# A change to a kernel

A Trainium2 kernel in raw Bass. Each change is traced through the code before it is run; then its result is given, and at the end why.

## The inputs

From the reference program:

~~~python
D_MODEL = 1024
BATCH = 1
SEQ = 256
DEPTH = 2
N_MIXERS = 2
D_FF = 2816
HG_HEADS = 8
HG_KEY = D_MODEL // HG_HEADS
HG_VAL = D_MODEL // HG_HEADS
HG_CHUNK = 64
FOX_HEADS = 16
FOX_HEAD_DIM = D_MODEL // FOX_HEADS
Q_BLOCK = 128
N_HG_LAYERS = (DEPTH + 1) // 2
N_FOX_LAYERS = DEPTH // 2
EPS = 1e-6
MASK_VALUE = -1e30
MIN_GATE = 1e-30
DEPTH_2 = 1
CHUNK = 64
SB_HEADS = 8
SB_HEAD_DIM = 64
SB_WIDTH = SB_HEADS * SB_HEAD_DIM
DA_HEADS = 4
DA_HEAD_DIM = 64
DA_V_DIM = 2 * DA_HEAD_DIM
DA_QK_WIDTH = DA_HEADS * 2 * DA_HEAD_DIM
DA_V_WIDTH = DA_HEADS * DA_V_DIM
N_SUB = 3
NEG = -1e30
IN_SIZES = (SB_WIDTH, SB_WIDTH, SB_WIDTH, DA_QK_WIDTH, DA_QK_WIDTH, DA_V_WIDTH, D_MODEL, D_MODEL)
IN_WIDTH = sum(IN_SIZES)
IN_SPLITS = tuple(int(v) for v in np.cumsum(IN_SIZES)[:-1])
_drawn_inputs = setup_inputs
def setup_inputs(seed=0):
    out = dict(first_inputs(seed))
    for name, value in second_inputs(seed + 1).items():
        if name != "x":
            out[name + "_2"] = value
    return out
def setup_inputs(seed=0):
    import zlib
    import numpy as np
    out = dict(_drawn_inputs(seed))
    spreads = {}
    factors = {'fox_q_norm_g': 7.245,
     'fox_k_norm_g': 8.0,
     'b_ada_2': 4.715,
     'da_lambda_q1_2': 40.574,
     'da_lambda_k1_2': 64.0,
     'da_lambda_q2_2': 2.96,
     'da_subln_2': 12.908}
    for name, (base, spread) in spreads.items():
        noise = np.random.default_rng([zlib.crc32(name.encode()), seed]).standard_normal(out[name].shape)
        drawn = base * np.exp(spread * noise) if base else spread * noise
        out[name] = __import__('jax').numpy.asarray(drawn.astype(out[name].dtype))
    for name, factor in factors.items():
        out[name] = (out[name] * factor).astype(out[name].dtype)
    return out
~~~

## The kernel

This version passes the check below. Parts that the changes do not touch are left out, as marked.

~~~python
import math
from contextlib import ExitStack
import numpy as np
import concourse.bass as bass
import concourse.mybir as mybir
from concourse.alu_op_type import AluOpType as ALU
F32 = mybir.dt.float32
F32R = mybir.dt.float32r
U8 = mybir.dt.uint8
ACT = mybir.ActivationFunctionType
AX_X = mybir.AxisListType.X
P = 128
T = 256
TILES = T // P
D = 1024
KD = D // P
F = 2816
FC = 256
NF = F // FC
COLS = 512
# ... lines 21 to 24 left out
HG_H = 8
# ... lines 26 to 39 left out
TM_IN = 5120
UP_BANK, HT_BANK, SMALL_BANK = 4, 6, 7
# ... lines 42 to 71 left out
    def __init__(self, kind, chunks, filled, seen, name, turned=None, norm=None):
        self.kind, self.chunks, self.filled = kind, chunks, tuple(filled)
        self.ffn, self.kept = seen["ffn"], seen["kept"]
        self.result = seen["result"]
        self.name, self.turned, self.norm = name, turned, norm
def plan():
    filled, stages = [0] * SLOTS, []
# ... lines 79 to 90 left out
        if kind in ("ffn", "out"):
# ... lines 92 to 108 left out
        self.engine, self.sem, self.n = engine, sem, 0
# ... lines 110 to 119 left out
def build(nc, a, out):
# ... lines 121 to 123 left out
    with ctx:
# ... lines 125 to 152 left out
        ps = ctx.enter_context(nc.psum_tensor("ps", [P, 8, COLS], F32))
# ... lines 154 to 182 left out
        xn = region(0, TILES, D)
# ... lines 184 to 199 left out
        def hg_kept(c, t):
            to, at = (hg_z, hg_qrow, hg_v)[c // 2], COLS * (c % 2)
            return to[:, t, at:at + COLS]
# ... lines 203 to 214 left out
        fx_qk = [region(2048 * half, TILES, D) for half in range(2)]
# ... lines 216 to 221 left out
        tm_p = region(0, TILES, TM_IN)
# ... lines 223 to 248 left out
        actT_hi_ready, actT_ready = sem("actT_hi_ready"), sem("actT_ready")
# ... lines 250 to 254 left out
        proj0_done = sem("proj0_done")
        kept0, kept1 = sem("kept0"), sem("kept1")
# ... lines 257 to 298 left out
        def acc(half, t):
            return ps[:, HALF * t + half, :]
# ... lines 301 to 303 left out
        def result_done(engine, st, t):
            if t == 0:
                engine.wait_ge(result0_done, st.result + 1)
            else:
                engine.wait_ge(split_used[3], st.filled[3] + (2 if st.kind == "ffn" else 1))
# ... lines 309 to 312 left out
        following = {id(st): nxt for st, nxt in zip(stages, stages[1:] + [None])}
# ... lines 314 to 317 left out
        def _(sp):
# ... lines 319 to 349 left out
            for st in stages:
                if st.kind == "ffn":
# ... lines 352 to 361 left out
                    down_weights(st, NF - 1, 3, 1)
                elif st.kind == "branch":
# ... lines 364 to 370 left out
                else:
# ... lines 372 to 375 left out
                    elif st.chunks > 2:
# ... lines 377 to 383 left out
        def _(pool):
# ... lines 385 to 387 left out
            pool.wait_ge(hT_turned, NF + 1)
# ... lines 389 to 428 left out
        def _(pe):
# ... lines 430 to 433 left out
            def turn_tile(st, src, t):
                pe.wait_ge(src_ready, 2 * st.turned + t + 1)
                for k in range(KD):
                    last = nc.tensor.transpose(ps[:, 2 * t + k // 4, (k % 4) * P:(k % 4 + 1) * P],
                                               src[:, t, k * P:(k + 1) * P], ident)
                    if k % 4 == 3:
                        last.then_inc(turned, 1)
            def turn_next(st, t):
                nxt = following[id(st)]
                if nxt is not None and nxt.norm is not None:
                    turn_tile(nxt, xn, t)
            def tile_product(st, to, b, t, between=None):
                tok = slice(t * P, (t + 1) * P)
                for k in range(KD):
                    s, w = 2 * b + k // 4, slice((k % 4) * COLS, (k % 4 + 1) * COLS)
                    if k == KD - 2 and between is not None:
                        between()
                    if k % 4 == 0:
                        pe.wait_ge(actT_ready, 4 * st.turned + 2 * t + k // 4 + 1)
                        pe.wait_ge(lo_ready[s], st.filled[s] + 1)
                    last = three(to, actT_hi[:, k, tok], actT_lo[:, k, tok], w_hi[:, s, w], w_lo[:, s, w],
                                 k == 0, k == KD - 1)
                    if k % 4 == 3 and t == TILES - 1:
                        last.then_inc(split_used[s], 1)
                return last
            def rounded_first(st, to, t, between=None):
                tok = slice(t * P, (t + 1) * P)
                for s in range(2):
                    pe.wait_ge(actT_hi_ready, 4 * st.turned + 2 * t + s + 1)
                    pe.wait_ge(lo_ready[s], st.filled[s] + 1)
                    for kk in range(4):
                        k, w = 4 * s + kk, slice(kk * COLS, (kk + 1) * COLS)
# ... lines 466 to 471 stand in the diff
                    for kk in range(4):
                        k, w = 4 * s + kk, slice(kk * COLS, (kk + 1) * COLS)
                        last = nc.tensor.matmul(to, actT_lo[:, k, tok], w_hi[:, s, w], start=False, stop=k == KD - 1,
                                                skip_group_check=True)
                    if t == TILES - 1:
# ... lines 477 to 488 stand in the diff
                if st.norm >= 6:
                    if st.norm == 7:
# ... lines 491 to 497 left out
            def ffn(st):
                filled, n = st.filled, st.ffn * NF
                def up(c, s):
                    slot, fills = (1, filled[1] + c) if s else first_slot(st, c)
                    pe.wait_ge(lo_ready[slot], fills + 1)
                    for t in range(TILES):
                        if s == 0:
                            pe.wait_ge(hidden_ready, 2 * (n + c) - 1 + t)
                        for kk in range(4):
# ... lines 507 to 509 left out
                            last = three(ps[:, UP_BANK + t, :], actT_hi[:, k, tok], actT_lo[:, k, tok],
# ... lines 511 to 527 left out
                def down(c, start):
                    pe.wait_ge(hT_ready, st.ffn * (NF - 1) + c + 1)
# ... lines 530 to 534 left out
                def down_half(s, f, t, start=False, stop=False, hi=hT_hi, lo=hT_lo, at=0):
                    tok = slice((t - at) * P, (t - at + 1) * P)
                    for half in range(HALF):
                        w = slice(f * D + half * COLS, f * D + (half + 1) * COLS)
                        last = three(acc(half, t), hi[:, f, tok], lo[:, f, tok], w_hi[:, s, w], w_lo[:, s, w], start, stop)
# ... lines 540 to 542 left out
                first_chunk(st, [ps[:, UP_BANK + t, :] for t in range(TILES)], up0_done)
# ... lines 544 to 551 left out
                with pe.Fori(2, NF - 1) as c:
                    up(c, 0)
                    turn_hidden(c - 1)
                    up(c, 1)
                    down(c - 1, False)
# ... lines 557 to 562 stand in the diff
                pe.wait_ge(lo_ready[3], filled[3] + 2)
                for t in range(TILES):
                    for f in range(2):
                        last = down_half(2, f, t)
                    if t == 0:
                        turn_hidden_tile(NF - 1, 1)
                    else:
# ... lines 570 to 579 stand in the diff
                filled = st.filled
                if not (isinstance(i, int) and i == 0):
                    pe.wait_ge(kept0, st.kept + 2 * i + b - 1)
                    pe.wait_ge(kept1, st.kept + 2 * i + b - 1)
                for s in (2 * b, 2 * b + 1):
                    pe.wait_ge(lo_ready[s], filled[s] + i + 1)
                    for t in range(TILES):
                        tok = slice(t * P, (t + 1) * P)
                        for kk in range(4):
                            k = 4 * (s % 2) + kk
                            w = slice(kk * COLS, (kk + 1) * COLS)
                            last = three(acc(b, t), actT_hi[:, k, tok], actT_lo[:, k, tok],
                                         w_hi[:, s, w], w_lo[:, s, w], k == 0, k == KD - 1)
                        if s % 2 and t == 0:
                            last.then_inc(proj0_done, 1)
                    last.then_inc(split_used[s], 1)
            def out_proj(st, src):
                tile_product(st, acc(0, 0), 0, 0, lambda: turn_tile(st, src, 1))
                tile_product(st, acc(1, 0), 1, 0).then_inc(result0_done, 1)
                tile_product(st, acc(0, 1), 0, 1)
                turn_next(st, 0)
                tile_product(st, acc(1, 1), 1, 1)
# ... lines 602 to 617 left out
            def hgrn(st):
                def turn(src, kind):
                    for t in range(TILES):
                        for h in range(HG_H):
                            last = nc.tensor.transpose(ps[:, 4 + 2 * t + h // 4, (h % 4) * P:(h % 4 + 1) * P],
                                                       src[:, t, h * P:(h + 1) * P], ident)
                            if h % 4 == 3:
                                last.then_inc(hg_turned, 1)
                def unit(c, t, between=None):
                    i, b = c // 2, c % 2
                    tok = slice(t * P, (t + 1) * P)
                    pe.wait_ge((kept0, kept1)[t], st.kept + c - 1)
                    for s in (2 * b, 2 * b + 1):
                        pe.wait_ge(lo_ready[s], st.filled[s] + i + 1)
                        if s % 2 and between is not None:
                            between()
                        for kk in range(4):
                            k, w = 4 * (s % 2) + kk, slice(kk * COLS, (kk + 1) * COLS)
                            last = three(acc(b, t), actT_hi[:, k, tok], actT_lo[:, k, tok],
# ... lines 637 to 639 left out
                    if t == 0:
                        last.then_inc(proj0_done if c < st.chunks - 2 else gates0_done, 1)
                def tile(r, t, h):
                    return r[:, t, h * P:(h + 1) * P]
                def score(n):
# ... lines 645 to 647 left out
                    for t in range(TILES):
# ... lines 649 to 651 left out
                        elif n:
# ... lines 653 to 663 left out
                def score_cross():
                    pe.wait_ge(hg_upd, 4 * 6 + 2)
                    pe.wait_ge(kept0, st.kept + st.chunks - 2)
                    pe.wait_ge(kept1, st.kept + st.chunks - 2)
# ... lines 668 to 671 left out
                def weigh(t):
# ... lines 673 to 675 left out
                    for h in range(HG_H):
                        to = ps[:, 4 + 2 * t + h // 4, (h % 4) * P:(h % 4 + 1) * P]
                        v = [hg_v[:, k, h * P:(h + 1) * P] for k in range(TILES)]
                        last = nc.tensor.matmul(to, hg_sc[:, t, h, :], v[t], start=True, stop=t == 0)
# ... lines 680 to 686 stand in the diff
                pe.wait_ge(kept1, st.kept + 2)
                turn(hg_z, 0)
                chunk(st, 1, 1)
                pe.wait_ge(kept0, st.kept + 4)
                pe.wait_ge(kept1, st.kept + 4)
# ... lines 692 to 712 left out
                unit(7, 1, lambda: turn_tile(by_name["hg_out"], hg_o, 0))
            def fox(st):
                def wait_bank(c, t):
                    if c < st.chunks - 2:
                        pe.wait_ge((kept0, kept1)[t], st.kept + (3 + 2 * (c - 4)) if t == 0 else st.kept + c)
                    else:
                        pe.wait_ge((kept0, kept1)[t], st.kept + st.chunks - 2)
                        if c == st.chunks - 1:
                            pe.wait_ge(fx_gate, t + 1)
                def unit(c, t, between=None):
# ... lines 723 to 725 left out
                    for s in (2 * b, 2 * b + 1):
                        pe.wait_ge(lo_ready[s], st.filled[s] + i + 1)
                        if s % 2 and between is not None:
                            between()
# ... lines 730 to 735 left out
                    if t == 0:
                        last.then_inc(proj0_done if c < st.chunks - 2 else gates0_done, 1)
# ... lines 738 to 749 left out
                def turn(half, banks):
                    for t in range(TILES):
                        pe.wait_ge(fx_normed, 2 * half + t + 1)
                    for n, bank in enumerate(banks):
                        if bank == 5:
                            pe.wait_ge(fx_negc_ready, 3)
                        for kk in range(2):
                            for t in range(TILES):
                                at = COLS * (1 - n // 2) + (2 * (n % 2) + kk) * P
                                last = nc.tensor.transpose(ps[:, bank, kk * T + t * P:kk * T + (t + 1) * P],
                                                           fx_qk[half][:, t, at:at + P], ident)
                        last.then_inc(fx_turned, 1)
                def score(g):
                    first = (4, 1)[g % 2]
                    if g == 1:
                        pe.wait_ge(kept0, st.kept + 4)
                        pe.wait_ge(kept1, st.kept + 4)
                    elif g:
# ... lines 768 to 795 left out
                def weigh(g):
                    pe.wait_ge(fx_pT_act, g + 1)
                    pe.wait_ge(fx_pT_dve, g + 1)
                    pe.wait_ge(kept0, st.kept + 5 + g // 2)
                    pe.wait_ge(kept1, st.kept + 5 + g // 2)
                    pT = fx_s[g % 2]
                    for hh in range(4):
# ... lines 803 to 805 left out
                        to = [ps[:, (4, 1)[g % 2], t * T + hh * FOX_D:t * T + (hh + 1) * FOX_D] for t in range(TILES)]
                        nc.tensor.matmul(to[0], b[0], v[0], start=True, stop=True, skip_group_check=True)
# ... lines 808 to 814 stand in the diff
                chunk(st, 1, 0)
                spread_gates()
                turn(0, (6, 7, 4, 5))
                chunk(st, 1, 1)
# ... lines 819 to 825 left out
                pe.wait_ge(kept1, st.kept + 5)
# ... lines 827 to 841 left out
                unit(7, 1, lambda: turn_tile(by_name["fox_out"], fx_v, 0))
            def token_mixer(st):
                mix = following[id(st)]
                def unit(c, t):
                    i, b = c // 2, c % 2
                    tok = slice(t * P, (t + 1) * P)
                    if c > 2:
                        pe.wait_ge((kept0, kept1)[t], st.kept + c)
# ... lines 850 to 857 left out
                    if t == 0:
                        last.then_inc(proj0_done, 1)
                def turn(at, first):
                    for k in range(4):
                        for t in range(TILES):
                            last = nc.tensor.transpose(ps[:, first + k // 2, (k % 2) * T + t * P:(k % 2) * T + (t + 1) * P],
                                                       tm_p[:, t, at + k * P:at + (k + 1) * P], ident)
                    last.then_inc(tm_turned, 1)
                def wait_kept(c):
                    pe.wait_ge(kept0, st.kept + c)
                    pe.wait_ge(kept1, st.kept + c)
                def sb_scores(j):
# ... lines 870 to 872 left out
                    elif j >= 2:
# ... lines 874 to 892 left out
                def sb_weigh(j):
# ... lines 894 to 897 left out
                    for hh in range(2):
                        h = 2 * j + hh
                        v = [tm_p[:, k, 1024 + h * SB_D:1024 + (h + 1) * SB_D] for k in range(TILES)]
# ... lines 901 to 905 left out
                def da_scores(h):
# ... lines 907 to 909 left out
                    elif h >= 2:
# ... lines 911 to 925 left out
                def da_weigh(h):
# ... lines 927 to 931 left out
                    v = [tm_p[:, k, 2560 + h * DA_V:2560 + (h + 1) * DA_V] for k in range(TILES)]
# ... lines 933 to 943 left out
                def branch_unit(n, half, t, between=None):
# ... lines 945 to 948 left out
                    else:
                        pe.wait_ge((kept0, kept1)[at], st.kept + st.chunks)
# ... lines 951 to 953 left out
                    for kk in range(4):
# ... lines 955 to 957 left out
                        if kk == 2 and between is not None:
                            between()
                        last = three(ps[:, 6 + at % 2, :], actT_hi[:, k, tok], actT_lo[:, k, tok],
                                     w_hi[:, s, w], w_lo[:, s, w], kk == 0, kk == 3)
                    if t:
# ... lines 963 to 973 stand in the diff
                pe.wait_ge(lam_ready, 1)
                turn(0, 4)
# ... lines 976 to 1025 left out
                branch_unit(1, 1, 1, lambda: turn_tile(by_name["tm_out"], tm_p[:, :, 3072:4096], 0))
# ... lines 1027 to 1033 left out
            for st in stages:
                if st.norm == 0:
                    turn_tile(st, xn, 0)
                if st.kind == "ffn":
                    ffn(st)
                elif st.name == "hg_in":
                    hgrn(st)
                elif st.name == "fox_in":
                    fox(st)
                elif st.name == "tm_in":
                    token_mixer(st)
                elif st.kind == "out":
                    out_proj(st, {"hg_out": hg_o, "fox_out": fx_v, "tm_out": tm_p[:, :, 3072:4096]}[st.name])
        @block.scalar
        def _(act):
            step = InOrder(act, act_step)
            def split_hi(s, n):
                act.wait_ge(raw_loaded[s], 32 * (n + 1))
                if positive(n):
                    act.wait_ge(split_used[s], n)
                nc.scalar.copy(w_hi[:, s, :], raw[:, s, :]).then_inc(hi_ready[s], 1)
            def turn(st, b):
                act.wait_ge(turned, 4 * st.turned + b + 1)
                src, ks, tok = turned_bank(b)
                if st.name == "hg_out":
                    last = nc.scalar.activation(actT_hi[:, ks, tok], src, ACT.Copy, scale=hg_g_col)
                elif st.norm is None:
                    last = nc.scalar.copy(actT_hi[:, ks, tok], src)
                else:
                    for kk in range(4):
                        k = ks.start + kk
                        if st.norm < 6:
                            last = nc.scalar.activation(actT_hi[:, k, tok], src[:, kk, :], ACT.Copy,
                                                        scale=norm_cols[:, st.norm * KD + k:st.norm * KD + k + 1])
                        else:
                            i = st.norm - 6
                            if b == kk == 0:
                                act.wait_ge(mod_ready, i + 1)
                            last = nc.scalar.activation(actT_hi[:, k, tok], src[:, kk, :], ACT.Identity,
                                                        bias=modc[:, i, 0, k:k + 1], scale=mod_scale[:, i, k:k + 1])
                last.then_inc(actT_hi_ready, 1)
            def norm(st, t):
                n = st.norm
                if n:
                    act.wait_ge(x_ready, 2 * (n - 1) + t + 1)
                else:
                    act.wait_ge(x_loaded[t], 16)
                nc.scalar.activation(junk[:, t, :], x[:, t, :], ACT.Square, accum_out=n_ss[:, t:t + 1]).then_inc(squares, 1)
                act.wait_ge(squares, 2 * n + t + 1)
                nc.scalar.activation(n_std[:, t:t + 1], n_ss[:, t:t + 1], ACT.Sqrt, bias=eps_col, scale=1.0 / D).then_inc(stds, 1)
            def post(st, t):
                i = st.result - 6
# ... lines 1086 to 1095 left out
            def second_chunk(st):
                if st.kind == "ffn":
                    split_hi(3, st.filled[3])
            def after_ffn(st, nxt):
                post(st, 0)
                if nxt is None:
                    post(st, 1)
                    return
# ... lines 1104 to 1114 stand in the diff
                        post(st, t)
                    norm(nxt, t)
                    for b in range(2):
                        if t == 0:
                            split_hi(b, nxt.filled[b])
                        elif b == 0:
                            second_chunk(nxt)
                        turn(nxt, 2 * t + b)
            def wide(st):
                if st.norm >= 6:
                    act.wait_ge(gate_wide, st.norm - 6 + 1)
                    act.wait_ge(ada_summed, ADA_N * 3)
                    nc.scalar.copy(gate_row.rearrange("p (h n) -> p h n", h=HALF), ps[:, HT_BANK:HT_BANK + 2, :])\
                        .then_inc(gate_row_ready, 1)
            def ffn(st):
                filled, n = st.filled, st.ffn * NF
# ... lines 1131 to 1139 stand in the diff
                wide(st)
                split_hi(1, filled[1] + 1)
                if st.norm == 0:
                    vectors()
                with act.Fori(1, NF - 1) as c:
                    split_hi(2, filled[2] + c - 1)
                    turned_hi(c - 1)
                    split_hi(0, filled[0] + c)
                    silu(c)
                    split_hi(1, filled[1] + c + 1)
# ... lines 1150 to 1156 stand in the diff
                        act.wait_ge(result0_done, st.result + 1)
# ... lines 1158 to 1166 stand in the diff
            def hgrn(st):
                def weights(c):
                    for s in (2 * (c % 2), 2 * (c % 2) + 1):
# ... lines 1170 to 1176 stand in the diff
                        act.wait_ge(gates0_done, b + 1)
                    else:
                        act.wait_ge(split_used[2 * b + 1], st.filled[2 * b + 1] + st.chunks // 2)
                    nc.scalar.activation(hg_g[:, t, b * COLS:(b + 1) * COLS], acc(b, t), ACT.Silu).then_inc(hg_gate, 1)
                nxt = following[id(st)]
# ... lines 1182 to 1205 left out
                split_hi(0, nxt.filled[0])
                split_hi(1, nxt.filled[1])
# ... lines 1208 to 1220 left out
                split_hi(2, nxt.filled[2])
                split_hi(3, nxt.filled[3])
                turn(nxt, 2)
                turn(nxt, 3)
            def fox(st):
                def weights(c):
                    for s in (2 * (c % 2), 2 * (c % 2) + 1):
                        split_hi(s, st.filled[s] + c // 2)
# ... lines 1229 to 1235 stand in the diff
                def gate(c, t):
                    b = c % 2
# ... lines 1238 to 1242 left out
                def squared(half):
                    for t in range(TILES):
                        if t:
                            act.wait_ge(kept1, st.kept + 2 * half + 2)
                        else:
                            act.wait_ge(kept0, st.kept + 2 * half + 2)
                            if half:
                                act.wait_ge(fx_mean, 2)
                        nc.scalar.activation(fx_sq[:, t, :], fx_qk[half][:, t, :], ACT.Square).then_inc(fx_squared, 1)
# ... lines 1252 to 1255 left out
                def queries(half, banks):
                    for n, bank in enumerate(banks):
# ... lines 1258 to 1270 left out
                def turned_p(g):
                    act.wait_ge(fx_pT, g + 1)
                    nc.scalar.copy(fx_s[g % 2][:, 0:COLS], ps[:, (4, 1)[g % 2], :]).then_inc(fx_pT_act, 1)
                nxt = following[id(st)]
# ... lines 1275 to 1306 left out
                split_hi(0, nxt.filled[0])
                split_hi(1, nxt.filled[1])
# ... lines 1309 to 1313 left out
                split_hi(2, nxt.filled[2])
                split_hi(3, nxt.filled[3])
                turn(nxt, 2)
                turn(nxt, 3)
            def token_mixer(st):
                mix = following[id(st)]
                nxt = following[id(mix)]
                def weights(c):
                    for s in (2 * (c % 2), 2 * (c % 2) + 1):
# ... lines 1323 to 1329 stand in the diff
                        .then_inc(tm_q_ready, 1)
                def softplus(j):
# ... lines 1332 to 1344 left out
                def keep_ya():
                    for b in range(2):
                        act.wait_ge(sb_y, 2 * b + 2)
                        nc.scalar.copy(ya_raw[:, 2 * b:2 * b + 2, :], ps[:, 4 + b, :].rearrange("p (k t) -> p k t", k=2))\
                            .then_inc(ya_kept, 1)
                def round_ya(t):
# ... lines 1351 to 1353 left out
                    else:
                        act.wait_ge(proj0_done, st.kept + st.chunks)
                    tok = slice(t * P, (t + 1) * P)
                    nc.scalar.copy(actT_hi[:, 0:4, tok], ya_raw[:, :, tok]).then_inc(ya_hi, 1)
# ... lines 1358 to 1365 left out
                def turned_probs(h):
# ... lines 1367 to 1369 left out
                    nc.scalar.copy(da_probsT[h % 2].rearrange("p a b -> p (a b)"), ps[:, 2 * (h % 2), 0:P + T])\
                        .then_inc(da_pT_ready, 1)
                def gates(n):
                    for t in range(TILES):
                        act.wait_ge((kept0, kept1)[t], st.kept + 8 + 2 * n)
                        g = tm_p[:, t, 3072 + n * D:3072 + (n + 1) * D]
# ... lines 1376 to 1413 left out
                split_hi(0, mix.filled[0])
                split_hi(1, mix.filled[1])
# ... lines 1416 to 1424 left out
                split_hi(2, mix.filled[2])
                act.wait_ge(yd_mean, 1)
                nc.scalar.activation(d_std, d_ss, ACT.Sqrt, bias=eps_col, scale=1.0 / DA_V).then_inc(yd_std, 1)
                split_hi(3, mix.filled[3])
                gates(1)
                split_hi(0, nxt.filled[0])
# ... lines 1431 to 1441 left out
            def vectors():
# ... lines 1443 to 1449 left out
                nc.scalar.copy(zf_hi[:, :, :], zf_raw[:, :, :]).then_inc(zf_rounded, 1)
# ... lines 1451 to 1474 left out
            for st in stages:
                nxt = following[id(st)]
                if st.kind == "ffn":
                    ffn(st)
                    after_ffn(st, nxt)
                elif st.name == "hg_in":
                    hgrn(st)
                elif st.name == "fox_in":
                    fox(st)
                elif st.name == "tm_in":
                    token_mixer(st)
                elif st.kind == "out":
# ... lines 1487 to 1489 left out
        def _(dve):
            step = InOrder(dve, dve_step)
            def split_lo(s, n):
                dve.wait_ge(hi_ready[s], n + 1)
                nc.vector.tensor_tensor(w_lo[:, s, :], raw[:, s, :], w_hi[:, s, :].bitcast(F32), ALU.subtract)\
                    .then_inc(lo_ready[s], 1)
            def turn(st, b):
# ... lines 1497 to 1501 left out
                elif st.norm is None:
                    last = nc.vector.tensor_tensor(lo, src, hi, ALU.subtract)
                elif st.norm < 6:
# ... lines 1505 to 1521 left out
            def norm(st, t):
                dve.wait_ge(stds, 2 * st.norm + t + 1)
                step(nc.vector.reciprocal(n_rstd[:, t:t + 1], n_std[:, t:t + 1]))
                nc.vector.tensor_scalar(xn[:, t, :], x[:, t, :], n_rstd[:, t:t + 1], None, ALU.mult).then_inc(src_ready, 1)
# ... lines 1526 to 1542 left out
            def residual(st, t):
                if st.result < 6:
                    result_done(dve, st, t)
                    for half in range(HALF):
                        at = x[:, t, half * COLS:(half + 1) * COLS]
                        last = nc.vector.scalar_tensor_tensor(at, acc(half, t), 1.0 if st.kind == "out" else 0.5, at,
                                                              ALU.mult, ALU.add)
                        if half == 0:
                            step.mark(last)
                    step.wait()
                    last.then_inc(x_ready, 1)
                else:
                    dve.wait_ge(post_std, 2 * (st.result - 6) + t + 1)
                    step(nc.vector.reciprocal(n_rstd[:, 2 + t:3 + t], n_std[:, 2 + t:3 + t]))
                    for half in range(HALF):
                        at = slice(half * COLS, (half + 1) * COLS)
                        step.mark(nc.vector.scalar_tensor_tensor(xn[:, t, at], acc(half, t), n_rstd[:, 2 + t:3 + t],
                                                                 gate_row[:, at], ALU.mult, ALU.mult))
                    step.wait()
                    nc.vector.tensor_tensor(x[:, t, :], x[:, t, :], xn[:, t, :], ALU.add).then_inc(x_ready, 1)
            def second_chunk(st):
                if st.kind == "ffn":
                    split_lo(3, st.filled[3])
            def after_ffn(st, nxt):
                if st.result < 6:
                    residual(st, 0)
                    last_lo(st, 1)
                else:
                    last_lo(st, 1)
                    residual(st, 0)
                if nxt is None:
# ... lines 1574 to 1599 stand in the diff
                def turned_lo(c):
                    dve.wait_ge(hT_hi_ready, st.ffn * (NF - 1) + c + 1)
                    nc.vector.tensor_tensor(hT_lo[:, :, :], ps[:, HT_BANK, :].rearrange("p (f t) -> p f t", f=2),
                                            hT_hi[:, :, :].bitcast(F32), ALU.subtract).then_inc(hT_ready, 1)
                def product(c):
                    for t in range(TILES):
                        dve.wait_ge(gate_ready, 2 * (n + c) + t + 1)
                        nc.vector.tensor_tensor(hidden[:, t, :], gate[:, t, :], ps[:, UP_BANK + t, FC:COLS], ALU.mult)\
                            .then_inc(hidden_ready, 1)
                product(0)
                split_lo(1, filled[1] + 1)
                if st.norm == 0:
                    vectors()
                with dve.Fori(1, NF - 1) as c:
                    split_lo(2, filled[2] + c - 1)
                    turned_lo(c - 1)
                    split_lo(0, filled[0] + c)
                    product(c)
                    split_lo(1, filled[1] + c + 1)
                split_lo(2, filled[2] + NF - 2)
                turned_lo(NF - 2)
                split_lo(3, filled[3] + 1)
                product(NF - 1)
                last_lo(st, 0)
# ... lines 1624 to 1629 stand in the diff
                                        hT_last_hi[:, :, :].bitcast(F32), ALU.subtract).then_inc(hT_last_ready, 1)
            def hgrn(st):
                def weights(c):
                    for s in (2 * (c % 2), 2 * (c % 2) + 1):
                        split_lo(s, st.filled[s] + c // 2)
# ... lines 1635 to 1641 stand in the diff
                    h, last_level = LEVELS[n], n == len(LEVELS) - 1
                    for t in range(TILES):
                        dve.wait_ge(hg_scored, 2 * n + t + 1)
# ... lines 1645 to 1655 left out
                def masked(n):
# ... lines 1657 to 1660 left out
                    for t in range(TILES):
                        if n == 0:
                            dve.wait_ge(hg_scored, t + 1)
                            to, got = hg_sc[:, t, :, :], ps[:, 4 + 2 * t:6 + 2 * t, :].rearrange("p b (h n) -> p (b h) n", h=4)
                            m_all = m.unsqueeze(1).to_broadcast([P, HG_H, P])
                        else:
                            dve.wait_ge(hg_masked, 2 * (n - 1) + t + 1)
                            to = hg_sc[:, t, :, :].rearrange("p g (n two h) -> p g n two h", two=2, h=h)[:, :, :, 1, :]
                            got = ps[:, 4 + 2 * (n % 2) + t, :].rearrange("p (g n h) -> p g n h", g=HG_H, h=h)
                            m_all = m.rearrange("p (n h) -> p n h", h=h).unsqueeze(1).to_broadcast([P, HG_H, P // (2 * h), h])
                        nc.vector.copy_predicated(to, m_all, got).then_inc(hg_masked, 1)
                nxt = following[id(st)]
# ... lines 1673 to 1716 left out
                split_lo(0, nxt.filled[0])
# ... lines 1718 to 1721 left out
                split_lo(1, nxt.filled[1])
# ... lines 1723 to 1744 left out
                split_lo(2, nxt.filled[2])
                split_lo(3, nxt.filled[3])
                turn(nxt, 2)
                turn(nxt, 3)
            def fox(st):
                def weights(c):
                    for s in (2 * (c % 2), 2 * (c % 2) + 1):
                        split_lo(s, st.filled[s] + c // 2)
                def keep(c):
# ... lines 1754 to 1760 stand in the diff
                def mean(half):
                    for t in range(TILES):
# ... lines 1763 to 1766 left out
                def normed(half):
# ... lines 1768 to 1770 left out
                    for t in range(TILES):
                        qk = fx_qk[half][:, t, :].rearrange("p (g n) -> p g n", n=FOX_D)
# ... lines 1773 to 1792 left out
                def keys(half, banks):
                    for n, bank in enumerate(banks):
# ... lines 1795 to 1839 left out
                nxt = following[id(st)]
# ... lines 1841 to 1873 left out
                split_lo(0, nxt.filled[0])
# ... lines 1875 to 1879 left out
                split_lo(1, nxt.filled[1])
# ... lines 1881 to 1888 left out
                split_lo(2, nxt.filled[2])
                split_lo(3, nxt.filled[3])
                turn(nxt, 2)
                turn(nxt, 3)
            def token_mixer(st):
                mix = following[id(st)]
                nxt = following[id(mix)]
                def weights(c):
                    for s in (2 * (c % 2), 2 * (c % 2) + 1):
                        split_lo(s, st.filled[s] + c // 2)
# ... lines 1899 to 1905 stand in the diff
                    nc.vector.tensor_copy(to.rearrange("p (b k) t -> p b (k t)", b=2), ps[:, first:first + 2, :])\
                        .then_inc(tm_k_ready, 1)
# ... lines 1908 to 1952 left out
                def gated(n, half, t):
# ... lines 1954 to 1959 left out
                    g = tm_p[:, t, 3072 + n * D + at:3072 + n * D + at + COLS]
                    nc.vector.tensor_tensor(g, g, ps[:, 6 + half, :], ALU.mult).then_inc(branch_gated, 1)
                    if n:
                        dve.wait_ge(branch_gated, 4 + 2 * t + half + 1)
                        ga = tm_p[:, t, 3072 + at:3072 + at + COLS]
# ... lines 1965 to 2093 left out
def kernel(**inputs):
# ... lines 2095 to 2103 left out
    got = run_bass_kernel_spmd(nc, [{f"{name}_dram": v for name, v in arrays.items()}], core_ids=[0])
    return got.results[0]["out_dram"]
~~~

## The check

Each version is built for the chip and then run in the instruction-level simulator with its race detector on. The run must end, and the outputs must be finite and agree with the reference within bounds. A version can fail by a data race, a semaphore race, a deadlock, NaN or inf, wrong values, a read of memory that it has not written, or a refusal by the build. The simulator fills memory that was never written with NaN and refuses most reads of bytes that still belong to an earlier tile. The race detector takes semaphore waits and drains, with what follows from them, as order. Queue order serves between TensorE's matmuls and transposes, except in the row-tile case below; on another engine it does not order a compute instruction's write after an earlier compute instruction's read, whatever the distance. It also counts as data races, when nothing orders them, two engines on one PSUM bank and 32-partition quadrant, reads included; two matmuls from different row tiles of one tiling mode into one bank and quadrant; and two Pool instructions in which different Q7 cores both read or both write the same 16 partitions, the cores being counted from each operand's start partition. A wait on an engine's compute instruction covers its earlier compute instructions. Most reads of SBUF or PSUM bytes last written under another tensor's name are refused, padding included.

## Change 1, to the kernel above

~~~diff
--- before.py
+++ after.py
@@ -466,6 +466,7 @@
                         for half in (w_hi, w_lo):
                             nc.tensor.matmul(to, actT_hi[:, k, tok], half[:, s, w], start=k == 0 and half is w_hi, stop=False,
                                              skip_group_check=True)
+                for s in range(2):
                     if s and between is not None:
                         between()
                     pe.wait_ge(actT_ready, 4 * st.turned + 2 * t + s + 1)
@@ -477,12 +478,8 @@
                         last.then_inc(split_used[s], 1)
                 return last
             def first_chunk(st, banks, tile0_done):
-                if st.kind == "ffn":
-                    rounded_first(st, banks[0], 0, lambda: turn_tile(st, xn, 1)).then_inc(tile0_done, 1)
-                    rounded_first(st, banks[1], 1)
-                    return
-                tile_product(st, banks[0], 0, 0, lambda: turn_tile(st, xn, 1)).then_inc(tile0_done, 1)
-                tile_product(st, banks[1], 0, 1)
+                rounded_first(st, banks[0], 0, lambda: turn_tile(st, xn, 1)).then_inc(tile0_done, 1)
+                rounded_first(st, banks[1], 1)
             def after_first_chunk(st):
                 if st.norm == 0:
                     turn_vectors()
@@ -557,6 +554,8 @@
                 up(NF - 1, 0)
                 turn_hidden(NF - 2)
                 up(NF - 1, 1)
+                nxt = following[id(st)]
+                early = nxt is not None and st.result < 6
                 pe.wait_ge(hT_ready, (st.ffn + 1) * (NF - 1))
                 turn_hidden_tile(NF - 1, 0)
                 pe.wait_ge(lo_ready[2], filled[2] + NF - 1)
@@ -570,10 +569,12 @@
                         last.then_inc(split_used[2], 1)
                     pe.wait_ge(hT_last_ready, 2 * st.ffn + t + 1)
                     for f in range(2):
+                        if f and t and early:
+                            turn_next(st, 0)
                         last = down_half(3, f, t, stop=f == 1, hi=hT_last_hi, lo=hT_last_lo, at=t)
                     last.then_inc(split_used[3] if t else result0_done, 1)
-                turn_next(st, 0)
-                nxt = following[id(st)]
+                if not early:
+                    turn_next(st, 0)
                 if nxt is not None and nxt.kind == "in" and nxt.norm > 1:
                     ada_reduce(0 if nxt.name == "fox_in" else 2)
             def chunk(st, i, b):
@@ -680,7 +681,7 @@
                         if t:
                             last = nc.tensor.matmul(to, hg_cross[:, h, :], v[0], start=False, stop=True)
                     last.then_inc(hg_out, 1)
-                first_chunk(st, [acc(0, t) for t in range(TILES)], proj0_done)
+                first_chunk(st, [ps[:, UP_BANK + t, :] for t in range(TILES)], proj0_done)
                 chunk(st, 0, 1)
                 chunk(st, 1, 0)
                 pe.wait_ge(kept0, st.kept + 2)
@@ -808,7 +809,7 @@
                         nc.tensor.matmul(to[1], b[1], v[0], start=True, stop=False, skip_group_check=True)
                         last = nc.tensor.matmul(to[1], b[2], v[1], start=False, stop=True, skip_group_check=True)
                     last.then_inc(fx_pv, 1)
-                first_chunk(st, [acc(0, t) for t in range(TILES)], proj0_done)
+                first_chunk(st, [ps[:, UP_BANK + t, :] for t in range(TILES)], proj0_done)
                 chunk(st, 0, 1)
                 after_second_chunk(st)
                 forget_gates()
@@ -963,11 +964,12 @@
                         last.then_inc(split_used[s], 1)
                     else:
                         last.then_inc(branch_half, 1)
-                first_chunk(st, [acc(0, t) for t in range(TILES)], proj0_done)
+                first_chunk(st, [ps[:, UP_BANK + t, :] for t in range(TILES)], proj0_done)
                 after_first_chunk(st)
+                chunk(st, 0, 1)
                 pe.wait_ge(lam_one, 1)
+                pe.wait_ge(kept1, st.kept + 1)
                 nc.tensor.matmul(ps[:, 5, 0:1], C["ones"][0:1, :], lam_one_col, start=True, stop=True).then_inc(lam_wide, 1)
-                chunk(st, 0, 1)
                 after_second_chunk(st)
                 unit(2, 0)
                 wait_kept(2)
@@ -1104,11 +1106,11 @@
                 norm(nxt, 0)
                 post(st, 1)
                 turn(nxt, 0)
+                turn(nxt, 1)
                 norm(nxt, 1)
-                for b in range(1, 4):
-                    if b == 2:
-                        second_chunk(nxt)
-                    turn(nxt, b)
+                second_chunk(nxt)
+                turn(nxt, 2)
+                turn(nxt, 3)
             def after_out(st, nxt):
                 for t in range(TILES):
                     if st is not None:
@@ -1131,9 +1133,11 @@
                 def turned_hi(c):
                     act.wait_ge(hT_turned, st.ffn * (NF + 1) + c + 1)
                     nc.scalar.copy(hT_hi[:, :, :], ps[:, HT_BANK, :].rearrange("p (f t) -> p f t", f=2)).then_inc(hT_hi_ready, 1)
-                def silu(c):
+                def silu(c, between=None):
                     act.wait_ge(up0_done, n + c + 1)
                     nc.scalar.activation(gate[:, 0, :], ps[:, UP_BANK, 0:FC], ACT.Silu).then_inc(gate_ready, 1)
+                    if between is not None:
+                        between()
                     act.wait_ge(split_used[1], filled[1] + c + 1)
                     nc.scalar.activation(gate[:, 1, :], ps[:, UP_BANK + 1, 0:FC], ACT.Silu).then_inc(gate_ready, 1)
                 silu(0)
@@ -1150,7 +1154,8 @@
                 split_hi(2, filled[2] + NF - 2)
                 turned_hi(NF - 2)
                 split_hi(3, filled[3] + 1)
-                silu(NF - 1)
+                nxt = following[id(st)]
+                silu(NF - 1, (lambda: split_hi(0, nxt.filled[0])) if nxt is not None else None)
                 def last_hi(t):
                     act.wait_ge(hT_turned, st.ffn * (NF + 1) + NF + t)
                     if t:
@@ -1158,9 +1163,7 @@
                     nc.scalar.copy(hT_last_hi[:, :, :], ps[:, HT_BANK + t, 0:2 * P].rearrange("p (f t) -> p f t", f=2))\
                         .then_inc(hT_last_rounded, 1)
                 last_hi(0)
-                nxt = following[id(st)]
                 if nxt is not None:
-                    split_hi(0, nxt.filled[0])
                     split_hi(1, nxt.filled[1])
                 load_sqrt()
                 last_hi(1)
@@ -1170,7 +1173,7 @@
                         split_hi(s, st.filled[s] + c // 2)
                 def keep(c):
                     act.wait_ge(proj0_done, st.kept + c + 1)
-                    nc.scalar.copy(hg_kept(c, 0), acc(c % 2, 0)).then_inc(kept0, 1)
+                    nc.scalar.copy(hg_kept(c, 0), acc(c % 2, 0) if c else ps[:, UP_BANK, :]).then_inc(kept0, 1)
                 def gate(c, t):
                     b = c % 2
                     if t == 0:
@@ -1229,7 +1232,7 @@
                 def keep(c):
                     act.wait_ge(proj0_done, st.kept + c + 1)
                     if c < 4:
-                        to, got = fx_qk[c // 2][:, 0, COLS * (c % 2):COLS * (c % 2 + 1)], acc(c % 2, 0)
+                        to, got = fx_qk[c // 2][:, 0, COLS * (c % 2):COLS * (c % 2 + 1)], acc(c % 2, 0) if c else ps[:, UP_BANK, :]
                     else:
                         to, got = fx_v[:, 0, COLS * (c % 2):COLS * (c % 2 + 1)], ps[:, 0, :]
                     nc.scalar.copy(to, got).then_inc(kept0, 1)
@@ -1323,7 +1326,7 @@
                         split_hi(s, st.filled[s] + c // 2)
                 def keep(c):
                     act.wait_ge(proj0_done, st.kept + c + 1)
-                    nc.scalar.copy(tm_p[:, 0, c * COLS:(c + 1) * COLS], acc(c, 0) if c < 2 else ps[:, 6, :]).then_inc(kept0, 1)
+                    nc.scalar.copy(tm_p[:, 0, c * COLS:(c + 1) * COLS], (ps[:, UP_BANK, :], acc(1, 0), ps[:, 6, :])[min(c, 2)]).then_inc(kept0, 1)
                 def queries(n, first, to):
                     act.wait_ge(tm_turned, n)
                     nc.scalar.mul(to.rearrange("p (b k) t -> p b (k t)", b=2), ps[:, first:first + 2, :], SB_D ** -0.5)\
@@ -1574,26 +1577,28 @@
                     residual(st, 1)
                     return
                 norm(nxt, 0)
-                split_lo(1, nxt.filled[1])
                 residual(st, 1)
                 turn(nxt, 0)
+                turn(nxt, 1)
                 norm(nxt, 1)
-                for b in range(1, 4):
-                    if b == 2:
-                        second_chunk(nxt)
-                    turn(nxt, b)
+                second_chunk(nxt)
+                turn(nxt, 2)
+                turn(nxt, 3)
                 diagonal_gate(nxt)
             def after_out(st, nxt):
-                for t in range(TILES):
-                    if st is not None:
-                        residual(st, t)
-                    norm(nxt, t)
-                    for b in range(2):
-                        if t == 0:
-                            split_lo(b, nxt.filled[b])
-                        elif b == 0:
-                            second_chunk(nxt)
-                        turn(nxt, 2 * t + b)
+                if st is not None:
+                    residual(st, 0)
+                norm(nxt, 0)
+                split_lo(0, nxt.filled[0])
+                turn(nxt, 0)
+                split_lo(1, nxt.filled[1])
+                if st is not None:
+                    residual(st, 1)
+                turn(nxt, 1)
+                norm(nxt, 1)
+                second_chunk(nxt)
+                turn(nxt, 2)
+                turn(nxt, 3)
                 diagonal_gate(nxt)
             def ffn(st):
                 filled, n = st.filled, st.ffn * NF
@@ -1624,6 +1629,7 @@
                 nxt = following[id(st)]
                 if nxt is not None:
                     split_lo(0, nxt.filled[0])
+                    split_lo(1, nxt.filled[1])
             def last_lo(st, t):
                 dve.wait_ge(hT_last_rounded, 2 * st.ffn + t + 1)
                 nc.vector.tensor_tensor(hT_last_lo[:, :, :], ps[:, HT_BANK + t, 0:2 * P].rearrange("p (f t) -> p f t", f=2),
@@ -1635,7 +1641,7 @@
                 def keep(c):
                     s = 2 * (c % 2) + 1
                     dve.wait_ge(split_used[s], st.filled[s] + c // 2 + 1)
-                    nc.vector.tensor_copy(hg_kept(c, 1), acc(c % 2, 1)).then_inc(kept1, 1)
+                    nc.vector.tensor_copy(hg_kept(c, 1), acc(c % 2, 1) if c else ps[:, UP_BANK + 1, :]).then_inc(kept1, 1)
                 def spread(v, h):
                     return v.unsqueeze(2).to_broadcast([P, D // (2 * h), h])
                 def update(n):
@@ -1754,7 +1760,7 @@
                     s = 2 * (c % 2) + 1
                     dve.wait_ge(split_used[s], st.filled[s] + c // 2 + 1)
                     if c < 4:
-                        to, got = fx_qk[c // 2][:, 1, COLS * (c % 2):COLS * (c % 2 + 1)], acc(c % 2, 1)
+                        to, got = fx_qk[c // 2][:, 1, COLS * (c % 2):COLS * (c % 2 + 1)], acc(c % 2, 1) if c else ps[:, UP_BANK + 1, :]
                     else:
                         to, got = fx_v[:, 1, COLS * (c % 2):COLS * (c % 2 + 1)], ps[:, 7, :]
                     nc.vector.tensor_copy(to, got).then_inc(kept1, 1)
@@ -1899,7 +1905,7 @@
                 def keep(c):
                     s = 2 * (c % 2) + 1
                     dve.wait_ge(split_used[s], st.filled[s] + c // 2 + 1)
-                    nc.vector.tensor_copy(tm_p[:, 1, c * COLS:(c + 1) * COLS], acc(c, 1) if c < 2 else ps[:, 7, :])\
+                    nc.vector.tensor_copy(tm_p[:, 1, c * COLS:(c + 1) * COLS], (ps[:, UP_BANK + 1, :], acc(1, 1), ps[:, 7, :])[min(c, 2)])\
                         .then_inc(kept1, 1)
                 def keys(n, first, to):
                     dve.wait_ge(tm_turned, n)
~~~

### Trace

1. The hunks in order:
   - PE `rounded_first`: the rounded products of both slots now come before the low-part products.
   - `first_chunk`: always uses `rounded_first`.
   - PE `ffn`: `early` puts `turn_next(st, 0)` (banks 0, 1) between f=0 and f=1 of tile 1's last `down_half`.
   - PE hgrn, fox, tm: first chunk goes to banks 4, 5 instead of 0, 2.
   - tm: `lam_wide` matmul (bank 5) moves behind `chunk(st, 0, 1)` and gains a wait on `kept1`.
   - ACT `after_ffn`: turns 0, 1 precede `norm(nxt, 1)`.
   - ACT `silu`/`ffn`: the next stage's `split_hi(0)` moves between the two tiles of the last silu.
   - ACT and DVE `keep`: c=0 reads banks 4 and 5.
   - DVE `after_ffn`, `after_out`: turns 0, 1 and `residual(st, 1)` reordered.
   - DVE `ffn`: `split_lo(1)` for the next stage joins `split_lo(0)`.

2. `rounded_first`, t=0. The first pass takes s=0,1 and k=0..7, with `start=k == 0 and half is w_hi`, so one start per tile. The second pass ends at k=7 with `stop`. `split_used[s]` rises only for t=1, once per slot, in the second pass, after every read of that slot. Is the group broken by `turn_tile(st, xn, 1)` in between? Those transposes write `2 * t + k // 4` = banks 2, 3; the accumulator is bank 4. A first_mm clears its own bank only, as the Trainium skill's PSUM page states, so the sum survives.

3. Can PE block there? The first pass needs `actT_hi_ready` >= 4*turned+2 and `lo_ready[0]`, `lo_ready[1]`. ACT now runs `turn(nxt, 0)`, `turn(nxt, 1)` before `norm(nxt, 1)`, and both need tile 0 transposed, not tile 1. `between` needs `src_ready` for tile 1, from DVE `norm(nxt, 1)`, which follows DVE turns 0 and 1; these wait for tile 0's transposes and ACT's rounded copies. After that, t=1 needs `actT_hi_ready` +3, +4, from ACT turns 2 and 3 after the transposes. No cycle.

4. The early turn. For `st.result < 6`, DVE runs `residual(st, 0)`, `last_lo(st, 1)`, `norm(nxt, 0)`. PE gives `result0_done` at t=0, then waits `hT_last_ready` for t=1, does f=0, and waits `src_ready`. That comes from `norm(nxt, 0)`, needing `stds`, which needs ACT `norm(nxt, 0)` on `x_ready` from `residual(st, 0)`. ACT's `last_hi(1)` needs `turn_hidden_tile(NF - 1, 1)`, issued at PE t=0 before `result0_done`. Nothing in that chain needs `split_used[3]`, unless ACT's `post(st, 0)` does for result < 6; the rest of `post` is left out, but its index `st.result - 6` is meant for results from 6 up.

5. Overwriting in the early turn. Banks 0, 1 hold `acc(0, 0)` and `acc(1, 0)`. DVE read both before `x_ready`, and `src_ready` is later on that chain. The tile 1 sums sit in banks 2, 3, so the group between f=0 and f=1 is untouched. ACT then writes `actT_hi` for the next stage; the wait on `turned` covers the earlier PE instructions, including `up(NF - 1, 1)`. Ordered.

6. `split_hi(0, nxt.filled[0])` inside the last silu. It needs `split_used[0]` from `up(NF - 1, 0)`, issued before `up(NF - 1, 1)`, whose tile 0 precedes the `up0_done` already waited for. Raw slot 0 is free after DVE's `split_lo(0, filled[0] + NF - 2)` in the last loop trip (c=9). Slot 3's load before it is already needed by `split_hi(3, filled[3] + 1)` above. So the load does not depend on gate tile 1. The loader's exact lines are left out. DVE `product(NF - 1)` is merely delayed.

7. DVE `split_lo(1, nxt.filled[1])` after `last_lo(st, 0)`. ACT gives `hi_ready[1]` after `last_hi(0)`, and `split_used[1]` comes from `up(NF - 1, 1)`. ACT needs nothing from DVE's later `residual`. `w_lo[1]` is free through `split_used[1]` and then `hi_ready[1]`. Closed.

8. DVE `after_out`. `residual(st, 1)` now precedes `turn(nxt, 1)`. For result < 6 it waits `split_used[3]`, from PE's `tile_product(st, acc(1, 1), 1, 1)`. PE reaches that after `turn_next(st, 0)`, needing `norm(nxt, 0)`, already issued. For tm_out it waits `post_std`, and ACT's `post(st, 1)` follows ACT `turn(nxt, 1)`, which needs tile 0's transposes but no DVE turn. `xn[:, 1]` is written after PE's `turn_next(st, 0)` has read `xn[:, 0]`. In `after_ffn` with result >= 6 ACT has `post(st, 1)` before turn 0, and DVE `residual(st, 1)` before turn 0: consistent.

9. Banks 4, 5 for the first chunk. Their former readers are the last silu and product of the preceding ffn. The final hidden turn needs `hidden`, produced after both reads; its exact wait is left out. `keep(0)` waits `proj0_done` (bank 4) or `split_used[1]` (bank 5), so both see finished sums. `chunk(st, 0, 1)` writes banks 1, 3, whose turned copies are complete because `rounded_first` for t=1 waited `actT_ready` +4.

10. Next writers of banks 4, 5. hgrn: `turn(hg_z, 0)` follows `kept0`, `kept1` >= st.kept+2. fox: `turn(0, (6, 7, 4, 5))` follows `chunk(st, 1, 0)`, which waits both counters at +1; so does `spread_gates()`. `forget_gates()` stands between `chunk(st, 0, 1)` and that wait. Could it write bank 5 while DVE's keep reads it? Its body is left out. `if bank == 5` shows gate data in bank 5 at some point, but either helper may put it there. `ada_reduce` before fox and tm, and `after_second_chunk`, are also unseen. These remain open, without a printed conflict.

11. tm. The lambda matmul writes `ps[:, 5, 0:1]`, where tile 1 of the first chunk now lies. The added `pe.wait_ge(kept1, st.kept + 1)` orders it after DVE's copy of bank 5. `turn(0, 4)` follows `wait_kept(2)` and `lam_ready`. Could DVE wait for `lam_wide` before `keep(0)` or before slots 2, 3 are split? That would deadlock; DVE's sequence is left out and no printed line shows it.

12. The three `keep` selections agree: `min(c, 2)` gives bank 4/5, then `acc(1, t)`, then 6/7. `acc(c % 2, t) if c` leaves c=1.. alone, and the conditional inside the fox tuple binds to its second element only. ACT and DVE may read PSUM.

13. Forecast: no printed line breaks. The riskiest new access is the lambda matmul in bank 5, closed by the wait on `kept1`; next is the early turn into banks 0, 1, closed by `src_ready`. The remaining doubt is in the unseen helpers around banks 4, 5 and in DVE's order for `lam_wide`. A pass is the likelier result.

Verdict before the run: it passes the check (chance of passing: 70 in 100).

### Result

The version passed the check.

## Why change 1 passed

A near version failed with a data race:

~~~text
PsumBankConflict: PSUM bank conflict (core 0): DVE READ(ps) and the earlier PE WRITE(ps) both use PSUM bank 0, partitions 0-31, and nothing orders them: the earlier instruction is PE instruction #879 and engine DVE is only synchronized with PE instructions through #863.
Prior Instruction I-1403 :  PE Matmult out=[dt.float32@ps_set:[[4096, 128], [1, 512]]] in=[dt.float32r@w_lo_set+3584:[[8192, 128], [1, 512]], dt.float32r@actT_hi_set+1792:[[2048, 128], [1, 128]]] start_tensor_calc=False stop_tensor_calc=False tile_size=(128, 128) tile_position=(0, 0) 
[cut]
~~~

From that version to this one (the hunks that bear on the fault; 6 others are left out):

~~~diff
--- before.py
+++ after.py
@@ -682,5 +682,5 @@
                             last = nc.tensor.matmul(to, hg_cross[:, h, :], v[0], start=False, stop=True)
                     last.then_inc(hg_out, 1)
-                first_chunk(st, [acc(0, t) for t in range(TILES)], proj0_done)
+                first_chunk(st, [ps[:, UP_BANK + t, :] for t in range(TILES)], proj0_done)
                 chunk(st, 0, 1)
                 chunk(st, 1, 0)
@@ -810,5 +810,5 @@
                         last = nc.tensor.matmul(to[1], b[2], v[1], start=False, stop=True, skip_group_check=True)
                     last.then_inc(fx_pv, 1)
-                first_chunk(st, [acc(0, t) for t in range(TILES)], proj0_done)
+                first_chunk(st, [ps[:, UP_BANK + t, :] for t in range(TILES)], proj0_done)
                 chunk(st, 0, 1)
                 after_second_chunk(st)
@@ -965,9 +965,10 @@
                     else:
                         last.then_inc(branch_half, 1)
-                first_chunk(st, [acc(0, t) for t in range(TILES)], proj0_done)
+                first_chunk(st, [ps[:, UP_BANK + t, :] for t in range(TILES)], proj0_done)
                 after_first_chunk(st)
+                chunk(st, 0, 1)
                 pe.wait_ge(lam_one, 1)
+                pe.wait_ge(kept1, st.kept + 1)
                 nc.tensor.matmul(ps[:, 5, 0:1], C["ones"][0:1, :], lam_one_col, start=True, stop=True).then_inc(lam_wide, 1)
-                chunk(st, 0, 1)
                 after_second_chunk(st)
                 unit(2, 0)
~~~

The easiest place to break is the first pass of `rounded_first`. It waits `actT_hi_ready`, which ACT raises, but not `actT_ready`. DVE may therefore still be reading the transposed tile 0 in banks 0 and 1 to form the low parts. In the passing version, `first_chunk(st, [ps[:, UP_BANK + t, :] for t in range(TILES)], proj0_done)` sends those products to banks 4 and 5.

The near version used `acc(0, t)`, banks 0 and 2. Its message names PE #879, writing bank 0. The operand `w_lo_set+3584` is slot 1 (2048 + 3*512), and `actT_hi_set+1792` is k=7 of tile 0, so this is the last of 8*2 = 16 rounded products. DVE is synchronized through #863, exactly 16 earlier. That is likely the last `down_half` product of the ffn before, which now follows the early transposes and raises the `split_used[3]` that DVE's `residual(st, 1)` waits for just before `turn(nxt, 0)`. The DVE read is likely the low-part subtract; the message does not name its line.

The deciding rule comes from the check and the message, and the Trainium skill's PSUM page states it too: two engines on one bank and quadrant need an order. Before the change, non-ffn stages used `tile_product`, which waits `actT_ready` before its first write of each half; ffn stages already used banks 4 and 5. The `keep` copies read the moved banks after `proj0_done` or `split_used`.

On a chip. No chip run of this version is shown, and a pass in the simulator leaves that open.

The trace in hindsight. Step 2, which places the accumulator in bank 4, and step 9, which covers the former readers and the copies of banks 4 and 5, carry the forecast. Between the rounded pass and the transposes' banks, step 2 looked only at a clearing of bits. It never asked whether the rounded pass overtakes DVE's read of banks 0 and 1, which is the reason for the new banks; step 13 ranked the lambda matmul as riskiest instead.

Steps 4, 6, 9, 10 and 11 rested partly on left-out lines (`post`, the loader, hidden turns, `forget_gates`, DVE's order). The pass settles these doubts for the check: no race in banks 4 and 5 and no deadlock over `lam_wide`.

To carry over. When a matmul pass is moved ahead of the wait on a second engine's reads, check whether its accumulator bank is one which that engine still reads, not only whether its operands are ready.
